# Additional tensor-engine warm-up matmuls inside the first weight chunk of the opening projection group

A Trainium2 kernel in Tile, reviewed for correctness before it was run.

## The reference

~~~python
import jax, jax.numpy as jnp
from jax import lax
import numpy as np
D_MODEL = 2048
BATCH = 1
SEQ = 256
DEPTH = 2
DEC_BATCH = 8
DEC_SEQ = 8
PAST_LEN = 2048
PAGE_SIZE = 128
N_AB_LAYERS = (DEPTH + 1) // 2
N_LRU_LAYERS = DEPTH // 2
CONV_W = 4
H_A = 8
DK_A = 128
DV_A = 128
H_B = 4
DK_B = 128
DV_B = 256
GLA_LOWRANK = 16
GLA_NORMALIZER = 16.0
W_LRU = D_MODEL
LRU_BLOCKS = 16
LRU_BW = W_LRU // LRU_BLOCKS
LRU_C = 8.0
CHUNK_A = 64
CHUNK_B = 16
KA = H_A * DK_A
VA = H_A * DV_A
KB = H_B * DK_B
VB = H_B * DV_B
AB_IN = 2 * KA + VA + 2 * H_A + VA + 2 * KB + VB + GLA_LOWRANK + VB
AB_OUT = VA + VB
EPS = 1e-6
kernel_name = 'hybrid_gdn_gla_rglru_step'
def _rmsnorm(x, g):
    xf = x.astype(jnp.float32)
    y = xf * lax.rsqrt(jnp.mean(xf * xf, axis=-1, keepdims=True) + EPS)
    return (y * g.astype(jnp.float32)).astype(x.dtype)
def _l2norm(x):
    xf = x.astype(jnp.float32)
    return xf * lax.rsqrt(jnp.sum(xf * xf, axis=-1, keepdims=True) + EPS)
def _causal_conv(x, buf, w, b=None):
    K = w.shape[0]
    T = x.shape[1]
    xp = jnp.concatenate([buf.astype(x.dtype), x], axis=1)
    y = xp[:, 0:T] * w[0]
    for j in range(1, K):
        y = y + xp[:, j:j + T] * w[j]
    if b is not None:
        y = y + b
    return y, xp[:, T:]
def _to_chunks(a, C):
    B, T = a.shape[0], a.shape[1]
    N = -(-T // C)
    a = jnp.pad(a, [(0, 0), (0, N * C - T)] + [(0, 0)] * (a.ndim - 2))
    a = a.reshape((B, N, C) + a.shape[2:])
    return jnp.transpose(a, (1, 0, 3, 2) + tuple(range(4, a.ndim)))
def _from_chunks(o, T):
    N, B, H, C, D = o.shape
    return jnp.transpose(o, (1, 0, 3, 2, 4)).reshape(B, N * C, H, D)[:, :T]
def _gated_delta_rule(q, k, v, g, beta, S0):
    T = q.shape[1]
    DV = v.shape[-1]
    C = min(CHUNK_A, T)
    q, k, v, g, beta = [_to_chunks(a.astype(jnp.float32), C) for a in (q, k, v, g, beta)]
    G = jnp.cumsum(g, axis=-1)
    incl = jnp.tril(jnp.ones((C, C), bool))
    strict = jnp.tril(jnp.ones((C, C), bool), -1)
    diff = G[..., :, None] - G[..., None, :]
    decay = jnp.where(incl, jnp.exp(jnp.where(incl, diff, 0.0)), 0.0)
    kb = k * beta[..., None]
    A = jnp.where(strict, jnp.einsum('nbhid,nbhjd->nbhij', kb, k) * decay, 0.0)
    rhs = jnp.concatenate([v * beta[..., None], kb * jnp.exp(G)[..., None]], axis=-1)
    sol = lax.linalg.triangular_solve(A + jnp.eye(C, dtype=jnp.float32), rhs,
                                      left_side=True, lower=True, unit_diagonal=True)
    u, w = sol[..., :DV], sol[..., DV:]
    qk = jnp.einsum('nbhid,nbhjd->nbhij', q, k) * decay
    qg = q * jnp.exp(G)[..., None]
    def step(S, inp):
        qg_c, k_c, u_c, w_c, G_c, qk_c = inp
        v_new = u_c - jnp.einsum('bhck,bhkv->bhcv', w_c, S)
        o = jnp.einsum('bhck,bhkv->bhcv', qg_c, S) + jnp.einsum('bhij,bhjv->bhiv', qk_c, v_new)
        g_last = G_c[..., -1]
        k_dec = k_c * jnp.exp(g_last[..., None] - G_c)[..., None]
        S = S * jnp.exp(g_last)[..., None, None] + jnp.einsum('bhck,bhcv->bhkv', k_dec, v_new)
        return S, o
    S, o = lax.scan(step, S0.astype(jnp.float32), (qg, k, u, w, G, qk))
    return _from_chunks(o, T), S
def _gla(q, k, v, gk, S0):
    T = q.shape[1]
    C = min(CHUNK_B, T)
    q, k, v, gk = [_to_chunks(a.astype(jnp.float32), C) for a in (q, k, v, gk)]
    Bc = jnp.cumsum(gk, axis=-2)
    incl = jnp.tril(jnp.ones((C, C), bool))
    qg = q * jnp.exp(Bc)
    A = jnp.where(incl, jnp.einsum('nbhik,nbhjk->nbhij', qg, k * jnp.exp(-Bc)), 0.0)
    intra = jnp.einsum('nbhij,nbhjv->nbhiv', A, v)
    def step(S, inp):
        qg_c, k_c, v_c, B_c, intra_c = inp
        o = jnp.einsum('bhck,bhkv->bhcv', qg_c, S) + intra_c
        b_last = B_c[..., -1, :]
        k_dec = k_c * jnp.exp(b_last[..., None, :] - B_c)
        S = S * jnp.exp(b_last)[..., None] + jnp.einsum('bhck,bhcv->bhkv', k_dec, v_c)
        return S, o
    S, o = lax.scan(step, S0.astype(jnp.float32), (qg, k, v, Bc, intra))
    return _from_chunks(o, T), S
def _ab_split_points():
    sizes = [2 * KA + VA, H_A, H_A, VA, KB, KB, VB, GLA_LOWRANK, VB]
    return [int(s) for s in np.cumsum(sizes)[:-1]]
def _ab_mixer(x, S_a, conv_a, S_b, w_in, conv_w, a_log, dt_bias, norm_a, w_lr, b_lr, norm_b, w_out):
    B, T, _ = x.shape
    f32 = jnp.float32
    proj = jnp.einsum('btd,de->bte', x, w_in)
    qkv, b_raw, a_raw, z_a, q_b, k_b, v_b, lr_b, z_b = jnp.split(proj, _ab_split_points(), axis=-1)
    qkv, new_conv_a = _causal_conv(qkv, conv_a, conv_w)
    qkv = jax.nn.silu(qkv)
    q_a, k_a, v_a = jnp.split(qkv, [KA, 2 * KA], axis=-1)
    q_a = _l2norm(q_a.reshape(B, T, H_A, DK_A)) * (DK_A ** -0.5)
    k_a = _l2norm(k_a.reshape(B, T, H_A, DK_A))
    v_a = v_a.reshape(B, T, H_A, DV_A)
    beta = jax.nn.sigmoid(b_raw.astype(f32))
    g = -jnp.exp(a_log.astype(f32)) * jax.nn.softplus(a_raw.astype(f32) + dt_bias.astype(f32))
    o_a, S_a_new = _gated_delta_rule(q_a, k_a, v_a, g, beta, S_a)
    o_a = _rmsnorm(o_a.astype(x.dtype), norm_a) * jax.nn.silu(z_a.reshape(B, T, H_A, DV_A))
    q_b = q_b.reshape(B, T, H_B, DK_B) * (DK_B ** -0.5)
    k_b = k_b.reshape(B, T, H_B, DK_B)
    v_b = v_b.reshape(B, T, H_B, DV_B)
    gk = jax.nn.log_sigmoid((jnp.einsum('btr,rk->btk', lr_b, w_lr) + b_lr).astype(f32)) / GLA_NORMALIZER
    o_b, S_b_new = _gla(q_b, k_b, v_b, gk.reshape(B, T, H_B, DK_B), S_b)
    o_b = _rmsnorm(o_b.astype(x.dtype), norm_b) * jax.nn.silu(z_b.reshape(B, T, H_B, DV_B))
    o = jnp.concatenate([o_a.reshape(B, T, VA), o_b.reshape(B, T, VB)], axis=-1)
    return jnp.einsum('bte,ed->btd', o, w_out), S_a_new, new_conv_a, S_b_new
def _lru_mixer(x, h0, conv_buf, w_in, conv_w, conv_b, w_a, b_a, w_x, b_x, lam, w_out, reset_first):
    B, T, _ = x.shape
    f32 = jnp.float32
    xb, gate = jnp.split(jnp.einsum('btd,de->bte', x, w_in), 2, axis=-1)
    xc, new_buf = _causal_conv(xb, conv_buf, conv_w, conv_b)
    xh = xc.reshape(B, T, LRU_BLOCKS, LRU_BW)
    r = jax.nn.sigmoid((jnp.einsum('btnc,ncd->btnd', xh, w_a).reshape(B, T, W_LRU) + b_a).astype(f32))
    i = jax.nn.sigmoid((jnp.einsum('btnc,ncd->btnd', xh, w_x).reshape(B, T, W_LRU) + b_x).astype(f32))
    log_a = -LRU_C * r * jax.nn.softplus(-lam.astype(f32))
    a = jnp.exp(log_a)
    mult = jnp.sqrt(-jnp.expm1(2.0 * log_a))
    if reset_first:
        mult = mult.at[:, 0].set(1.0)
    bx = mult * i * xc.astype(f32)
    def step(h, inp):
        a_t, b_t = inp
        h = a_t * h + b_t
        return h, h
    hT, hs = lax.scan(step, h0.astype(f32), (jnp.swapaxes(a, 0, 1), jnp.swapaxes(bx, 0, 1)))
    y = jnp.swapaxes(hs, 0, 1).astype(x.dtype) * jax.nn.silu(gate)
    return jnp.einsum('btw,wd->btd', y, w_out), hT, new_buf
def _trunk(x, st_delta, st_dconv, st_gla, st_lru, st_lconv, ab_norm, ab_w_in, ab_conv_w, ab_a_log,
           ab_dt_bias, ab_norm_a, ab_gla_w_lr, ab_gla_b_lr, ab_norm_b, ab_w_out, lru_norm, lru_w_in,
           lru_conv_w, lru_conv_b, lru_w_a, lru_b_a, lru_w_x, lru_b_x, lru_lambda, lru_w_out,
           final_norm, reset_first):
    n_delta, n_dconv, n_gla, n_lru, n_lconv = [], [], [], [], []
    for l in range(DEPTH):
        j = l // 2
        if l % 2 == 0:
            h = _rmsnorm(x, ab_norm[j])
            y, sa, ca, sb = _ab_mixer(h, st_delta[j], st_dconv[j], st_gla[j], ab_w_in[j], ab_conv_w[j],
                                      ab_a_log[j], ab_dt_bias[j], ab_norm_a[j], ab_gla_w_lr[j],
                                      ab_gla_b_lr[j], ab_norm_b[j], ab_w_out[j])
            n_delta.append(sa)
            n_dconv.append(ca)
            n_gla.append(sb)
        else:
            h = _rmsnorm(x, lru_norm[j])
            y, hl, cl = _lru_mixer(h, st_lru[j], st_lconv[j], lru_w_in[j], lru_conv_w[j], lru_conv_b[j],
                                   lru_w_a[j], lru_b_a[j], lru_w_x[j], lru_b_x[j], lru_lambda[j],
                                   lru_w_out[j], reset_first)
            n_lru.append(hl)
            n_lconv.append(cl)
        x = x + y
    return (_rmsnorm(x, final_norm), jnp.stack(n_delta), jnp.stack(n_dconv), jnp.stack(n_gla),
            jnp.stack(n_lru), jnp.stack(n_lconv))
def setup_inputs(seed: int = 0) -> dict:
    key = jax.random.key(seed)
    ks = iter(jax.random.split(key, 32))
    f32 = jnp.float32
    def nrm(shape, scale):
        return jax.random.normal(next(ks), shape, f32) * scale
    NA, NL = N_AB_LAYERS, N_LRU_LAYERS
    out_scale = 0.5
    x_prompt = nrm((BATCH, SEQ, D_MODEL), 1.0)
    x_sample = nrm((DEC_BATCH, DEC_SEQ, D_MODEL), 1.0)
    state_delta = nrm((NA, DEC_BATCH, H_A, DK_A, DV_A), DK_A ** -0.5)
    state_delta_conv = nrm((NA, DEC_BATCH, CONV_W - 1, 2 * KA + VA), 1.0)
    state_gla = nrm((NA, DEC_BATCH, H_B, DK_B, DV_B), 0.1)
    state_lru = nrm((NL, DEC_BATCH, W_LRU), 0.5)
    state_lru_conv = nrm((NL, DEC_BATCH, CONV_W - 1, W_LRU), 1.0)
    ab_norm = 1.0 + nrm((NA, D_MODEL), 0.02)
    ab_w_in = nrm((NA, D_MODEL, AB_IN), D_MODEL ** -0.5)
    ab_conv_w = nrm((NA, CONV_W, 2 * KA + VA), CONV_W ** -0.5)
    ab_a_log = jnp.log(jax.random.uniform(next(ks), (NA, H_A), f32, 1.0, 16.0))
    dt = jnp.exp(jax.random.uniform(next(ks), (NA, H_A), f32, float(np.log(1e-3)), float(np.log(1e-1))))
    ab_dt_bias = dt + jnp.log(-jnp.expm1(-dt))
    ab_norm_a = 1.0 + nrm((NA, DV_A), 0.02)
    ab_gla_w_lr = nrm((NA, GLA_LOWRANK, KB), GLA_LOWRANK ** -0.5)
    ab_gla_b_lr = nrm((NA, KB), 0.01)
    ab_norm_b = 1.0 + nrm((NA, DV_B), 0.02)
    ab_w_out = nrm((NA, AB_OUT, D_MODEL), AB_OUT ** -0.5 * out_scale)
    lru_norm = 1.0 + nrm((NL, D_MODEL), 0.02)
    lru_w_in = nrm((NL, D_MODEL, 2 * W_LRU), D_MODEL ** -0.5)
    lru_conv_w = nrm((NL, CONV_W, W_LRU), CONV_W ** -0.5)
    lru_conv_b = nrm((NL, W_LRU), 0.01)
    lru_w_a = nrm((NL, LRU_BLOCKS, LRU_BW, LRU_BW), LRU_BW ** -0.5)
    lru_b_a = nrm((NL, W_LRU), 0.01)
    lru_w_x = nrm((NL, LRU_BLOCKS, LRU_BW, LRU_BW), LRU_BW ** -0.5)
    lru_b_x = nrm((NL, W_LRU), 0.01)
    u = jax.random.uniform(next(ks), (NL, W_LRU), f32, 0.9, 0.999)
    s = u ** (1.0 / LRU_C)
    lru_lambda = jnp.log(s) - jnp.log1p(-s)
    lru_w_out = nrm((NL, W_LRU, D_MODEL), W_LRU ** -0.5 * out_scale)
    final_norm = 1.0 + nrm((D_MODEL,), 0.02)
    return {'x_prompt': x_prompt, 'x_sample': x_sample,
            'state_delta': state_delta, 'state_delta_conv': state_delta_conv, 'state_gla': state_gla,
            'state_lru': state_lru, 'state_lru_conv': state_lru_conv,
            'ab_norm': ab_norm, 'ab_w_in': ab_w_in, 'ab_conv_w': ab_conv_w, 'ab_a_log': ab_a_log,
            'ab_dt_bias': ab_dt_bias, 'ab_norm_a': ab_norm_a, 'ab_gla_w_lr': ab_gla_w_lr,
            'ab_gla_b_lr': ab_gla_b_lr, 'ab_norm_b': ab_norm_b, 'ab_w_out': ab_w_out,
            'lru_norm': lru_norm, 'lru_w_in': lru_w_in, 'lru_conv_w': lru_conv_w, 'lru_conv_b': lru_conv_b,
            'lru_w_a': lru_w_a, 'lru_b_a': lru_b_a, 'lru_w_x': lru_w_x, 'lru_b_x': lru_b_x,
            'lru_lambda': lru_lambda, 'lru_w_out': lru_w_out, 'final_norm': final_norm}
def reference(x_prompt, x_sample, state_delta, state_delta_conv, state_gla, state_lru, state_lru_conv,
              ab_norm, ab_w_in, ab_conv_w, ab_a_log, ab_dt_bias, ab_norm_a, ab_gla_w_lr, ab_gla_b_lr,
              ab_norm_b, ab_w_out, lru_norm, lru_w_in, lru_conv_w, lru_conv_b, lru_w_a, lru_b_a,
              lru_w_x, lru_b_x, lru_lambda, lru_w_out, final_norm):
    weights = (ab_norm, ab_w_in, ab_conv_w, ab_a_log, ab_dt_bias, ab_norm_a, ab_gla_w_lr, ab_gla_b_lr,
               ab_norm_b, ab_w_out, lru_norm, lru_w_in, lru_conv_w, lru_conv_b, lru_w_a, lru_b_a,
               lru_w_x, lru_b_x, lru_lambda, lru_w_out, final_norm)
    Bp = x_prompt.shape[0]
    f32 = jnp.float32
    z_delta = jnp.zeros((N_AB_LAYERS, Bp, H_A, DK_A, DV_A), f32)
    z_dconv = jnp.zeros((N_AB_LAYERS, Bp, CONV_W - 1, 2 * KA + VA), x_prompt.dtype)
    z_gla = jnp.zeros((N_AB_LAYERS, Bp, H_B, DK_B, DV_B), f32)
    z_lru = jnp.zeros((N_LRU_LAYERS, Bp, W_LRU), f32)
    z_lconv = jnp.zeros((N_LRU_LAYERS, Bp, CONV_W - 1, W_LRU), x_prompt.dtype)
    y_prompt, p_delta, p_dconv, p_gla, p_lru, p_lconv = _trunk(
        x_prompt, z_delta, z_dconv, z_gla, z_lru, z_lconv, *weights, True)
    y_sample, s_delta, s_dconv, s_gla, s_lru, s_lconv = _trunk(
        x_sample, state_delta, state_delta_conv, state_gla, state_lru, state_lru_conv, *weights, False)
    return (y_prompt, y_sample, p_delta, p_dconv, p_gla, p_lru, p_lconv,
            s_delta, s_dconv, s_gla, s_lru, s_lconv)
_drawn_inputs = setup_inputs
def setup_inputs(seed=0):
    import zlib
    import numpy as np
    out = dict(_drawn_inputs(seed))
    spreads = {}
    factors = {'ab_norm_a': 27.199,
     'ab_gla_b_lr': 8.0,
     'ab_norm_b': 31.427,
     'lru_norm': 2.743,
     'lru_b_a': 37.626,
     'lru_b_x': 24.082,
     'final_norm': 7.971,
     'lru_conv_b': 3.117}
    for name, (base, spread) in spreads.items():
        noise = np.random.default_rng([zlib.crc32(name.encode()), seed]).standard_normal(out[name].shape)
        drawn = base * np.exp(spread * noise) if base else spread * noise
        out[name] = __import__('jax').numpy.asarray(drawn.astype(out[name].dtype))
    for name, factor in factors.items():
        out[name] = (out[name] * factor).astype(out[name].dtype)
    return out
~~~

## The kernel before

This version passed the check below.

Parts that the change does not touch are left out, as marked.

~~~python
from contextlib import ExitStack
import concourse.bass as bass
import concourse.tile as tile
from concourse import mybir
from concourse._compat import with_exitstack
F32 = mybir.dt.float32
F32R = mybir.dt.float32r
U32 = mybir.dt.uint32
AF = mybir.ActivationFunctionType
OP = mybir.AluOpType
PSUM = bass.MemoryType.PSUM
P = 128
D = 2048
KT = D // P
TP = 256
TS = 64
NT = TP + TS
NB = 8
EPS = 1e-6
HA = 8
HB = 4
C_QKV, C_B, C_A, C_ZA = 0, 3072, 3080, 3088
C_QB, C_KB, C_VB, C_LR, C_ZB = 4112, 4624, 5136, 6160, 6176
XW = 3 + TP + NB * 11
XA = TP + 9 * 11
LAG = 0
ENG = ()
WARM = 7
NEAR = 8
HP = 10
HE = 50
KEPT = 8
# ... lines 33 to 36 left out
QS = 128 ** -0.5
HELD = {(14, 15): (3,), (14, 21): (0, 2), (14, 27): (4,), (14, 33): (1,)}
WAITS = {
# ... lines 40 to 66 left out
def hybrid_step(ctx, tc, x_cols, x_rows, w_head, w_dense, w_small, w_lr, w_gate, par_a, par_b, par_c, gains, last_gain,
# ... lines 68 to 71 left out
    bt_d = nc.dram_tensor("bt_scratch", (4, P, P), F32, kind="Internal").ap()
    bd_d = nc.dram_tensor("bd_scratch", (16, 4, 32, 32), F32, kind="Internal").ap()
    xd_d = nc.dram_tensor("xd_scratch", (16, 4, 32, 32), F32, kind="Internal").ap()
    kt_d = nc.dram_tensor("kt_scratch", (4, 32, 4, P), F32, kind="Internal").ap()
    wv_d = nc.dram_tensor("wv_scratch", (4, 32, 4, P), F32, kind="Internal").ap()
    vk_d = nc.dram_tensor("vk_scratch", (2, 32, 4, 3 * P), F32, kind="Internal").ap()
    xt_d = nc.dram_tensor("xt_scratch", (4, P, P), F32, kind="Internal").ap()
    const = ctx.enter_context(tc.tile_pool(name="const", bufs=1))
    wpool = ctx.enter_context(tc.tile_pool(name="wpool", bufs=1))
    xpool = ctx.enter_context(tc.tile_pool(name="xpool", bufs=1))
    opool = ctx.enter_context(tc.tile_pool(name="opool", bufs=1))
    psum = ctx.enter_context(tc.tile_pool(name="psum", bufs=1, space=PSUM))
    def bank(name):
        return psum.tile([P, 512], F32, name=name, tag="bg", bufs=4)
    def bank4(name):
        return psum.tile([P, 4, P], F32, name=name, tag="bg", bufs=4)
# ... lines 88 to 106 left out
    def behind(i):
        tc.add_manual_dep(i.ins, marks[-1].name, mybir.DependencyInfo(
            mybir.DependencyClass.NoSync, mybir.DependencyReason.DATA), reason="issue_after")
    def order(i, j):
        tc.add_manual_dep(i.ins, getattr(j, "ins", j).name, mybir.DependencyInfo(
            mybir.DependencyClass.NoSync, mybir.DependencyReason.DATA), reason="issue_after")
    def slot(n_lo=1):
# ... lines 114 to 116 left out
        if len(marks) > LAG:
            m = marks[-1 - LAG]
            for i in traced[k0:]:
                if i.engine.name in ENG:
                    tc.add_manual_dep(i, m.name, mybir.DependencyInfo(
# ... lines 122 to 131 left out
    ident = const.tile([P, P], F32, name="ident")
    umask = const.tile([P, P], F32, name="umask")
    slmask = const.tile([P, P], F32, name="slmask")
    u8mask = const.tile([P, P], F32, name="u8mask")
    sl8mask = const.tile([P, P], F32, name="sl8mask")
    ones = const.tile([P, P], F32, name="ones")
    u32mask = const.tile([P, P], F32, name="u32mask")
    cm = const.tile([P, 4, P], F32, name="cm")
    rm8 = const.tile([P, 8], F32, name="rm8")
    rm4 = const.tile([P, 4], F32, name="rm4")
    bm16 = const.tile([P, 16], F32, name="bm16")
    seg = const.tile([P, NT], F32, name="seg")
    mhalf = const.tile([P, 16], F32, name="mhalf")
    rr = const.tile([P, 3], F32, name="rr")
    rb0 = const.tile([P, NT], F32, name="rb0")
    rb1 = const.tile([P, NT], F32, name="rb1")
    pa = const.tile([P, 24, 28], F32, name="pa")
    pb = const.tile([P, 16, 43], F32, name="pb")
    pc = const.tile([P, 7], F32, name="pc")
    clam = const.tile([P, 16], F32, name="clam")
    nclam = const.tile([P, 16], F32, name="nclam")
    sm = const.tile([P, NT + P], F32, name="sm")
    em = const.tile([P, 2], F32, name="em")
    nlow = const.tile([P, 2], F32, name="nlow")
    ones_r = const.tile([P, P], F32R, name="ones_r")
    sl_r = const.tile([P, P], F32R, name="sl_r")
    far = const.tile([P, P], F32, name="far")
    far8 = const.tile([P, P], F32, name="far8")
    gth = const.tile([P, 20], F32R, name="gth")
    gtl = const.tile([P, 20], F32R, name="gtl")
    soft = const.tile([P, 36], F32, name="soft")
    gt = soft[:, :20]
    beta = const.tile([P, 20], F32, name="beta")
    es = const.tile([P, 120], F32, name="es")
    gcum = const.tile([P, 20], F32, name="gcum")
    gend = const.tile([P, 16], F32, name="gend")
    ebs = const.tile([P, 4, 8], F32, name="ebs")
    dta = const.tile([P, 2, 8], F32, name="dta")
    xh = [xpool.tile([P, NT], F32R, name=f"xh{k}") for k in range(KT)]
    xl = [xpool.tile([P, NT], F32R, name=f"xl{k}") for k in range(KT)]
    ob = [opool.tile([P, 4, NT], F32, name=f"ob{k}") for k in range(4)]
# ... lines 173 to 178 left out
    def load_chunk(i, engs=None):
# ... lines 180 to 182 left out
        t = wpool.tile([P, 2, 512], F32, name="wst", tag="wst", bufs=3)
# ... lines 184 to 190 left out
    def load_first():
        for i in range(3):
            t = wst[i] = wpool.tile([P, 2, 512], F32, name="wst", tag="wst", bufs=3)
# ... lines 194 to 199 left out
    def split_first():
        h, l = [wpool.tile([P, 512], F32R, name=n, tag=n, bufs=6) for n in ("wh", "wl")]
# ... lines 202 to 207 left out
    def split_chunk(i, a):
# ... lines 209 to 211 left out
        if k >= KT - KEPT + 6:
            h, l = [fin["w"].tile([P, 512], F32R, name=f"{n}{k}") for n in ("wh", "wl")]
        else:
            h = wpool.tile([P, 512], F32R, name="wh", tag="wh", bufs=6)
            l = wpool.tile([P, 512], F32R, name="wl", tag="wl", bufs=6)
# ... lines 217 to 220 left out
    def run_last(g):
        accs = [psum.tile([P, 512], F32, name="acc", tag="acc", bufs=4) for _ in range(4)]
# ... lines 223 to 227 left out
        def product(f, k, cols):
            fs = slice(f * P, (f + 1) * P)
            for w, x, j in parts(k):
                mm = pe.matmul(accs[f][:, cols], w[:, fs], x[:, cols], start=(k == 0 and j == 0),
                               stop=(k == KT - 1 and j == 2), skip_group_check=True)
            marks.append(mm.ins)
        for kc in range(8):
# ... lines 235 to 262 left out
            behind(mm)
        out = [t.rearrange("p f t -> p (f t)") for t in env["hs"]]
        outs = [(t[:, :4 * n].rearrange("p (f t) -> p f t", f=4), t[:, 4 * n:].rearrange("p (f t) -> p f t", f=4))
                for t in out]
        late = iter(range(KT - KEPT, KT))
        def run(c):
            for _ in range(c):
                k = next(late)
                for w, x, j in parts(k):
                    mm = pe.matmul(turned, x[:, first], w, start=False, stop=(k == KT - 1 and j == 2),
                                   skip_group_check=True)
                marks.append(mm.ins)
        sums = fin["w"].tile([P, 2], F32, name="fsums")
        with tc.issue_after(fin["last"].ins):
            act.activation(sums[:, 0:1], ones[:, 0:1], AF.Sqrt)
        run(1)
        ps = psum.tile([P, 2, P], F32, name="fsp", tag="bg", bufs=4)
        for c, a in enumerate((P, NT - P)):
            behind(pe.matmul(ps[:, c, 0:1], fin["sqa"][:, a:a + P], ones[:, 0:1], start=(c == 0), stop=True,
                             skip_group_check=True))
        root(rr[:, 0:2], ps[:, 0:2, 0])
        with tc.issue_after(fin["last"].ins):
            for f in (2, 3):
                gain(f, P, NT)
        run(2)
        rows = bank("frow")
        for c, a in ((0, 0), (1, TS)):
            behind(pe.transpose(rows[:, a:a + P], rr[:, c:c + 1].to_broadcast([P, P]), ident))
        def scale(m, half, rows, f0=0, f1=4, eng=sp):
            a, b = ((P, NT), (0, P))[half]
            o = outs[m][half][:, f0:f1]
            dve.tensor_mul(o, ob[m][:, f0:f1, a:b], rows[:, None, :b - a].to_broadcast([P, f1 - f0, b - a]))
            at = half * 4 * n
            eng.dma_start(y_cols[m, :, at + f0 * (b - a):at + f1 * (b - a)], o)
        ps = bank("fss")
        behind(pe.matmul(ps[:, 0:1], fin["sqa"][:, first], ones[:, 0:1], start=True, stop=True))
        dve.tensor_scalar(sums[:, 0:1], ps[:, 0:1], 1.0 / D, EPS, op0=OP.mult, op1=OP.add)
        run(KEPT - 3)
        for m in range(4):
            scale(m, 0, rows)
        act.activation(fin["sq"].rearrange("p f t -> p (f t)")[:, :512], turned, AF.Square,
                       accum_out=sums[:, 1:2])
        act.activation(rr[:, 2:3], sums[:, 1:2], AF.Sqrt, scale=1.0 / D, bias=sums[:, 0:1])
        dve.reciprocal(rr[:, 2:3], rr[:, 2:3])
        row = psum.tile([P, 512], F32, name="frs", tag="acc", bufs=4)
        pe.transpose(row[:, :P], rr[:, 2:3].to_broadcast([P, P]), ident)
        o = out[3][:, 4 * n:]
        dve.scalar_tensor_tensor(o, turned, rr[:, 2:3], fin["gr"], op0=OP.mult, op1=OP.mult)
        act.dma_start(y_cols[3, :, 4 * n:], o)
        for m in range(2):
            scale(m, 1, row)
        scale(2, 1, row, 0, 2)
        scale(2, 1, row, 2, 4, act)
    def ahead(i):
        return () if i == 0 else (i + 1,) if i < 4 else (5, 6) if i == 4 else (i + 2,)
    def run_group(g, hook=None, n_lo=1):
        if g["before"]:
            g["before"]()
        accs = [psum.tile([P, 512], F32, name="acc", tag="acc", bufs=4) for _ in range(4)]
        for kc in range(8):
            i = pos[0]
            pos[0] += 1
            if i < NEAR:
                load_chunk(i + 3)
            def product(f, a, parts=(0, 1, 2)):
                k = 2 * kc + a
                h, l = whl[i, a]
                fs = slice(f * P, (f + 1) * P)
                o = accs[f][:, :NT]
                for j in parts:
                    mm = pe.matmul(o, (h, h, l)[j][:, fs], (xh, xl, xh)[j][k], start=(k == 0 and j == 0),
                                   stop=(k == KT - 1 and j == 2))
                marks.append(mm.ins)
                for t in HELD.get((chunks[i][0], 8 * kc + 2 * f + a), ()):
                    for x in held[t]:
                        order(x, mm)
            if i == 0:
                for j in range(3):
                    for f in range(4):
                        product(f, 0, (j,))
            for f in range(4):
                if hook:
                    hook(kc, f)
                for a in range(2):
                    if 0 < i < 3:
                        product((2 * f + a) % 4, f // 2)
                    elif i or a:
                        product(f, a)
                    if a == 0:
                        slot(n_lo)
                if f == 1 and i >= NEAR:
                    for c in range(i + (3 if i == NEAR else 4), i + 5):
                        load_chunk(c)
                if kc == 7 and f == 0 and hasattr(g["evac"], "late"):
                    g["evac"].late()
                if kc == 7:
                    with tc.high_priority(offset=HE):
                        g["evac"](f, accs[f])
                if f % 2 == 0:
                    with tc.high_priority(offset=HP):
                        for c in ahead(i):
                            if c < 5:
                                with tc.issue_after(env["xs"][2 * i + 1].ins):
                                    split_chunk(c, f // 2)
                            else:
                                split_chunk(c, f // 2)
                slot(n_lo)
        if g["after"]:
            g["after"]()
    def softplus_small(ws, out, x, shape, nm):
        u, s, s2 = [ws.tile(shape, F32, name=nm + n, tag=nm + n) for n in ("u", "s", "s2")]
        act.activation(u, x, AF.Abs)
        i = act.activation(u, u, AF.Exp, scale=-1.0)
        dve.tensor_scalar(s, u, 2.0, None, op0=OP.add)
        dve.reciprocal(s, s)
        dve.tensor_mul(s, s, u)
        dve.tensor_mul(s2, s, s)
        dve.scalar_tensor_tensor(out, s2, 17.0 / 15, s2, op0=OP.add, op1=OP.mult)
        for n in (13, 11, 9, 7, 5, 3):
            dve.scalar_tensor_tensor(out, out, 17.0 / n, s2, op0=OP.add, op1=OP.mult)
        dve.scalar_tensor_tensor(out, out, 17.0, s, op0=OP.add, op1=OP.mult)
        dve.tensor_scalar(u, x, 0.0, 17.0 / 2, op0=OP.max, op1=OP.mult)
        dve.tensor_add(out, out, u)
        return i
    def spread_rows(ps, r):
        for c in range(3):
            a = min(c * P, NT - P)
            behind(pe.transpose(ps[:, a:a + P], r[:, c:c + 1].to_broadcast([P, P]), ident))
    def token_sums(ps, sq, start, stop):
        n = sq.shape[1]
        for c in range((n + P - 1) // P):
            a = min(c * P, n - P)
            behind(pe.matmul(ps[:, c, :], sq[:, a:a + P], ones, start=start and c == 0, stop=stop,
                             skip_group_check=True))
    def root(r, sums):
        dve.tensor_scalar(r, sums, 1.0 / D, EPS, op0=OP.mult, op1=OP.add)
        pool.tensor_tensor(r, r, mhalf[:r.shape[0], :r.shape[1]], OP.pow)
    def row_from(sums, out, nm):
        root(rr, sums)
        yield from wait("row_rstd.2")
        row = bank(nm + "row")
        spread_rows(row, rr)
        yield from wait("row_rstd.3")
        act.activation(out, row[:, :NT], AF.Copy)
    def row_rstd(sq, out, nm):
        ps = bank4(nm + "ps")
        token_sums(ps, sq, True, True)
        yield from wait("row_rstd.1")
        yield from row_from(ps[:, 0:3, 0], out, nm)
    def samp(t, lo_=256):
        return t[:, lo_:lo_ + TS].rearrange("p (b t) -> p b t", b=NB)
    def evac_padded(xp, acc, rb):
        s = xp[:, 259:XW].rearrange("p (b u) -> p b u", u=11)
        dve.tensor_mul(xp[:, 3:259], xp[:, 3:259] if acc is None else acc[:, :256], rb[:, :256])
        dve.tensor_mul(s[:, :, 3:11], s[:, :, 3:11] if acc is None else samp(acc), samp(rb))
        return xp, s
    def weave(*gens):
        live = list(gens)
        while live:
# ... lines 422 to 442 left out
    def conv_state_out(ws, slab_, out):
        stc = ws.tile([P, 4, 27], F32, name="stc", tag="stc", bufs=1)
# ... lines 445 to 451 left out
    start_p = tc.tile_pool(name="start", bufs=1, side="right")
    start = start_p.__enter__()
    smw = start.tile([P, KT, 32], F32, name="smw")
# ... lines 455 to 462 left out
    def slab():
        return env["keep"].tile([P, 4, XA], F32, name="slab", tag="slab", bufs=1)
# ... lines 465 to 467 left out
    def evac_conv_a(slot_name, half, part):
# ... lines 469 to 474 left out
        def late():
            if part < 2 and half:
                until("gd")
            p_ = env["keep"] if part == 0 else env["lay0b"]
            st["t"] = p_.tile([P, 4, TP], F32, name="qkv", tag=("QP", "KP", "VP")[part], bufs=2)
            env[slot_name, half] = st["t"]
        first = not (half or part)
        def evac(f, acc):
# ... lines 483 to 494 left out
            def taps():
# ... lines 496 to 499 left out
                y = ws.tile([P, XW], F32, name="yc", tag="yc", bufs=2)
# ... lines 501 to 515 left out
        def after():
            tails.append(conv_state_out(env["ws"], st["p"], dconv[:, st["ft"]:st["ft"] + 4, :]))
            if part == 2 and half == 0:
                hi.append(later(lambda: lo.append(delta_half(0))))
            if part == 0 and half == 1:
                hi.append(later(lambda: lo.extend([delta_half(1), delta_sample()])))
        evac.late = late
# ... lines 523 to 532 left out
    def small_work():
# ... lines 534 to 543 left out
        ts_ = ws.tile([P, 3, 32], F32, name="ts_", tag="ts_")
# ... lines 545 to 548 left out
        arg = ws.tile([P, 36], F32, name="ar", tag="ar")
        ar = arg[:, :20]
        dt = ws.tile([P, 20], F32, name="dt", tag="dt")
        al = ws.tile([P, 20], F32, name="al", tag="al")
# ... lines 553 to 572 left out
        gm = ws.tile([P, 5, 16], F32, name="gm", tag="gm")
# ... lines 574 to 618 left out
    def quad_a(q, ws, nbuf):
        U = q.U
        t = lambda nm, shape=[P, 4, P], bufs=nbuf, tag=None: ws.tile(shape, F32, name=nm, tag=tag or nm, bufs=bufs)
# ... lines 622 to 645 left out
        if q.n == 32:
            ug = ws.tile([P, 2, 4, P], F32R, name="ug", tag="ab", bufs=1)
            ug = [ug[:, i] for i in range(2)]
        else:
            ug = [ws.tile([P, 4, P], F32R, name="ug", tag="qm", bufs=2) for _ in range(2)]
# ... lines 651 to 662 left out
        if q.late:
            ps = summed(ones_r, "gr")
            q.eg = t("eg", bufs=q.nbuf, tag="lg" if q.n == 32 else "eg")
            for u in range(U):
# ... lines 667 to 714 left out
    def invert32(ws, first):
        n, U = 32, 8
        ab = ws.tile([P, n, n], F32, name="ab", tag="ab")
        xi = ws.tile([P, n, 8], F32, name="xi", tag="xi")
        tmp = ws.tile([P, 80], F32, name="tmp", tag="tmpi")
        xt = ws.tile([P, 8, n], F32, name="xt", tag="xt")
# ... lines 721 to 739 left out
    def invert(ws, n_units, n):
        nb = P // n
        parts = nb * n_units
        ab = ws.tile([parts, n, n], F32, name="ab", tag="ab")
        xi = ws.tile([parts, n, n], F32, name="xi", tag="xi")
        xt = ab
        tmp = ws.tile([parts, n * n // 4], F32, name="tmp", tag="tmpi")
# ... lines 747 to 763 left out
    def load_inv(q, ws):
# ... lines 765 to 768 left out
        else:
            q.xt = ws.tile([P, 4, P], F32, name="XT", tag="XT")
# ... lines 771 to 773 left out
    def quad_out(q, ws, po, u0, U, dst, dst_cols):
        so = ws.tile([P, 4], F32, name="so", tag="so", bufs=2)
        for u in range(U):
            j = ws.tile([P, P], F32, name="junk", tag="junk", bufs=1)
# ... lines 778 to 781 left out
        on = ws.tile([P, 4, P], F32, name="on", tag=q.on_tag, bufs=q.nbuf if q.on_tag == "lg" else 1)
# ... lines 783 to 789 left out
    def quad_front(qs, x, x2, pt, xt, xc):
# ... lines 791 to 800 left out
        bank8 = lambda name: psum.tile([P, 8, 64], F32, name=name, tag="bg", bufs=4)
# ... lines 802 to 833 left out
    def quad_b(q, ws, half, c):
        t = lambda nm, shape=[P, 4, P], bufs=1: ws.tile(shape, F32, name=nm, tag=nm, bufs=bufs)
        U = 4
        S = env.get(("S", half))
# ... lines 838 to 853 left out
        wv = ws.tile([P, 4, P], F32, name="wv", tag="X", bufs=1)
# ... lines 855 to 864 left out
        if c == 0:
            S = ob[2][:, :, 0:P]
# ... lines 867 to 875 left out
    def delta_half(half):
        with tc.tile_pool(name=f"gdn{half}", bufs=1, side="right", reuse_waits="tile") as ws:
# ... lines 878 to 882 left out
            xc = ws.tile([P, 8, 32], F32, name="xc", tag="X", bufs=1)
            xt = ws.tile([P, 8, P], F32, name="XT", tag="XT")
# ... lines 885 to 888 left out
            z = ws.tile([P, 8, 96], F32, name="xz", tag="ab", bufs=1)
            pool.memset(z, 0.0)
            pt = [ws.tile([P, 4, 64], F32, name="xp", tag=tag) for tag in ("xi", "xt")]
# ... lines 892 to 899 left out
    def delta_sample():
        with tc.tile_pool(name="gdns", bufs=1, side="right", reuse_waits="tile") as ws:
            q = quad_sample()
            t = lambda nm, shape=[P, 4, P], bufs=1: ws.tile(shape, F32, name=nm, tag=nm, bufs=bufs)
            sts = {}
            def load(u):
                st = ws.tile([P, 2, 8, P], F32, name="st", tag="ST", bufs=2)
# ... lines 907 to 927 left out
            for pr in range(2):
# ... lines 929 to 958 left out
                wv = ws.tile([P, 4, P], F32, name="wv", tag="pt", bufs=1)[:, :2]
# ... lines 960 to 965 left out
                so = ws.tile([P, 2, 2], F32, name="so", tag="so", bufs=2)
                for v in range(2):
                    for a in range(2):
                        j = ws.tile([P, P], F32, name="junk", tag="junk", bufs=1)
# ... lines 970 to 977 left out
                on = ws.tile([P, 2, P], F32, name="on", tag="bt", bufs=1)
# ... lines 979 to 998 left out
    def sample_states(first, last):
        ws = env["upd"]
        def fetch(name, src, off, n, w, bufs):
            t = ws.tile([P, n, w], F32, name=name, tag=name, bufs=bufs)
# ... lines 1003 to 1005 left out
        def parts(t, name, n, w, *cols):
            h = ws.tile([P, n, w], F32R, name=name + "h", tag=name + "h", bufs=1)
            o = ws.tile([P, n, w], F32R, name=name + "p", tag=name + "p", bufs=2)
# ... lines 1009 to 1033 left out
        def state_in(j):
            if j >= last:
                return
            if j < 16:
                st = ws.tile([P, 8, P], F32, name="ust", tag="ust", bufs=5)
                behind(sp.dma_start(st.rearrange("p (e b) v -> p e b v", e=2), pair(state_delta, j)))
                raw["s", j] = raw["s", j + 1] = st
            else:
                u, r = divmod(j - 16, 4)
                hb, h = r % 2, 2 * u + r // 2
                st = ws.tile([P, 4, 256], F32, name="ugt", tag="ust", bufs=5)
                behind(sp.dma_start(st, state_gla[h, :, 4 * hb:4 * hb + 4, :]))
                raw["s", j] = st
        def products(n, w, k, v):
            ps = [psum.tile([P, n, w], F32, name="usn", tag="bg", bufs=4) for _ in range(4)]
# ... lines 1049 to 1120 left out
    def evac_plain(tag, slot_name, idx, smp, scale=None):
        st = {}
        def late():
            until(("a", 1) if idx else ("b", 0))
            p_ = env["keep"] if tag == "QP" else env["lay0b"]
            st["t"] = p_.tile([P, 4, TP], F32, name="gp", tag=tag, bufs=2)
# ... lines 1127 to 1139 left out
    def gla_out(ws, po, n, dst, par="", prompt=True):
        so = ws.tile([P, 1], F32, name="gso", tag="gso" + par, bufs=2)
        j = ws.tile([P, 256], F32, name="gjunk", tag="gjunk" + par, bufs=1)
# ... lines 1143 to 1146 left out
        on = ws.tile([P, 256], F32, name="gon", tag="gon" + par, bufs=1)
# ... lines 1148 to 1158 left out
    def gla_decays():
        yield from wait("gla_decays.8")
        gk = env["gk"] = env["lay0b"].tile([P, 4, NT], F32, name="gk")
# ... lines 1162 to 1195 left out
    def gla_head(h, ws):
        qs16, kns, krs = env["qs16"], env["kns"], env["krs"]
        par = str(h % 2)
        t = lambda nm, shape, bufs=1: ws.tile(shape, F32, name=nm, tag=nm + par, bufs=bufs)
# ... lines 1200 to 1265 left out
        S = t("gS", [P, 256])
# ... lines 1267 to 1301 left out
    def gla():
        qs16, kns, krs = env["qs16"], env["kns"], env["krs"]
        first_p, first = opened("glst", "right")
        def state(pool_, h):
            st = pool_.tile([P, 8, 256], F32, name="st", tag="ST", bufs=1 if pool_ is first else 2)
# ... lines 1307 to 1309 left out
        with tc.tile_pool(name="glap", bufs=1, side="right", reuse_waits="tile") as ws:
            for h in (0, 2):
                yield from weave(gla_head(h, ws), gla_head(h + 1, ws))
        with tc.tile_pool(name="glas", bufs=1, side="right", reuse_waits="tile") as ws:
            t = lambda nm, shape, bufs=1: ws.tile(shape, F32, name=nm, tag=nm, bufs=bufs)
# ... lines 1315 to 1358 left out
    def evac_gate(idx, dst):
        st = {}
        def late():
# ... lines 1362 to 1373 left out
            st["z"] = (p_.tile([P, 4, TP], F32, name="zp", tag=tag, bufs=2), zs)
# ... lines 1375 to 1416 left out
    def evac_res(m):
        st = {}
        def before():
            def load():
                st["x0"] = env["ws2"].tile([P, 4, NT], F32, name="x0r", tag="x0r", bufs=1)
# ... lines 1422 to 1430 left out
        def sumsq():
            ws = env["ws2"]
            sq = ws.tile([P, 4, NT], F32, name="sq", tag="sq", bufs=1)
            act.activation(sq, ob[m], AF.Square)
            yield from wait("evac_res_sumsq.1")
            if m == 0:
                env["sqa"] = ws.tile([P, NT], F32, name="sqa", tag="sqa", bufs=1)
                dve.tensor_reduce(env["sqa"], sq.rearrange("p f t -> p t f"), axis=mybir.AxisListType.X, op=OP.add)
            else:
                s1 = ws.tile([P, NT], F32, name="sq1", tag="sq1", bufs=1)
# ... lines 1441 to 1454 left out
    def evac_lru(m):
# ... lines 1456 to 1459 left out
        def late():
            if m >= 2:
                until(("s", m - 2))
            st["x"] = env["ws2"].tile([P, 4, NT], F32, name="xc", tag="xc", bufs=2)
        def evac(f, acc):
# ... lines 1465 to 1471 left out
            def taps():
                y = ws.tile([P, XW], F32, name="yc", tag="yc", bufs=2)
# ... lines 1474 to 1488 left out
        def scan_work():
            ws = env["ws2"]
            xc = st["x"]
            w = ws.tile([P, 2, 4, P], F32, name="wax", tag="wax", bufs=1)
            sp.dma_start(w, w_gate[m])
            yield from wait("scan_work.1")
            wh = ws.tile([P, 2, 4, P], F32R, name="waxh", tag="waxh", bufs=1)
            wl = ws.tile([P, 2, 4, P], F32R, name="waxl", tag="waxl", bufs=1)
            xch = ws.tile([P, 4, NT], F32R, name="xch", tag="th")
            xcl = ws.tile([P, 4, NT], F32R, name="xcl", tag="aa")
# ... lines 1499 to 1508 left out
            rr = ws.tile([P, 4, NT], F32, name="rr", tag="rr")
            ii = ws.tile([P, 4, NT], F32, name="ii", tag="ii")
# ... lines 1511 to 1520 left out
            th = ws.tile([P, 4, NT], F32, name="th", tag="th")
            aa = ws.tile([P, 4, NT], F32, name="aa", tag="aa")
# ... lines 1523 to 1539 left out
            t8 = ws.tile([P, 4, 8], F32, name="t8", tag="t8")
# ... lines 1541 to 1552 left out
            ht = ws.tile([P, 4, 9], F32, name="ht", tag="ht")
# ... lines 1554 to 1575 left out
            hs = env["hs"][m]
            for f in range(4):
                dve.tensor_mul(hs[:, f, :], hs[:, f, :], z[:, f, :])
                if f % 2:
                    yield from wait("evac_gate2_apply.2")
            env["done"].add(("y", m))
        def after():
            lo.append(apply())
        evac.late = late
        return None, evac, after
    for m in range(4):
        add(evac_gate2(m))
    fin = {}
    def evac_fin(m):
        def evac(f, acc, a=0, b=NT):
            x = ob[m][:, f, a:b]
            added = dve.tensor_add(x, acc[:, a:b], x)
            if m == 3:
                sq = fin["sq"][:, f, a:b]
                i = act.activation(sq, x, AF.Square)
                with tc.issue_after(added.ins):
                    for e in (f - 1, f)[f == 0:1 + (f == 3)]:
                        dve.tensor_add(fin["sqa"][:, a:b], fin["sqa"][:, a:b], fin["sq"][:, e, a:b])
                if f > 1:
                    with tc.issue_after(i.ins):
                        gain(f - 2, a, b)
                if f == 3:
                    fin["last"] = i
        def gain(f, a, b):
            x = ob[3][:, f, a:b]
            return scaled(x, x, pb[:, 12 + f, 42:43])
        def work():
            sq = fin["sq"]
            act.activation(sq, ob[m], AF.Square)
            yield from wait("evac_fin_work.1")
            dve.tensor_add(sq[:, 0:2], sq[:, 0:2], sq[:, 2:4])
            yield from wait("evac_fin_work.2")
            if m:
                dve.tensor_add(sq[:, 0], sq[:, 0], sq[:, 1])
                dve.tensor_add(fin["sqa"], fin["sqa"], sq[:, 0])
            else:
                dve.tensor_add(fin["sqa"], sq[:, 0], sq[:, 1])
            yield from wait("evac_fin_work.3")
            for f in range(4):
                scaled(ob[m][:, f, :], ob[m][:, f, :], pb[:, 4 * m + f, 42:43])
                yield from wait("evac_fin_work.4")
        def after():
            if m < 3:
                tails.append(work())
            else:
                drain(tails)
                fin["gain"] = gain
        return None, evac, after
    for m in range(4):
        add(evac_fin(m))
    gcol = const.tile([P, KT], F32, name="gcol")
    pbk = const.tile([P, 3], F32, name="pbk")
    load_x(sp, 0, 1)
    act.dma_start(gcol, gains)
    load_first()
    load_x(sp, 6, 2)
    dve.memset(ones, 1.0)
    dve.memset(mhalf, -0.5)
    pool.iota(seg, pattern=[[1, NT]], base=0, channel_multiplier=-1, allow_small_or_imprecise_dtypes=True)
    dve.tensor_scalar(ident, seg[:, :P], 0.0, None, op0=OP.is_equal)
    fb = start.tile([P, 3, P], F32, name="fb")
    for i, pat in enumerate(([[1, 16], [0, 8]], [[1, 4], [0, 32]], [[0, 2], [1, 8], [0, 8]])):
        pool.iota(fb[:, i, :], pattern=pat, base=0, channel_multiplier=0, allow_small_or_imprecise_dtypes=True)
    pool.iota(cm, pattern=[[-1, 4], [0, 4], [1, 4], [0, 8]], base=0, channel_multiplier=0,
              allow_small_or_imprecise_dtypes=True)
    row = start.tile([P, 3], mybir.dt.int32, name="row")
    pool.iota(row, pattern=[[0, 3]], base=0, channel_multiplier=1)
    low = start.tile([P, 2], mybir.dt.int32, name="low")
    dve.tensor_copy(low, row[:, 0:2])
    pool.iota(bm16, pattern=[[1, 16]], base=0, channel_multiplier=0, allow_small_or_imprecise_dtypes=True)
    act.activation(start.tile([P, 1], F32, name="table"), mhalf[:, 0:1], AF.Copy)
    warm = bank("warm")
    for _ in range(WARM):
        pe.matmul(warm[:, :P], ones, ones, start=True, stop=True)
    def x_tile(k):
        env["xs"][k] = split_x(ob[k // 4][:, k % 4, :], k, gcol[:, k:k + 1])
    same = start.tile([P, P], F32, name="same")
    def masks():
        pool.tensor_scalar(umask, seg[:, :P], 0.0, None, op0=OP.is_ge)
        pool.tensor_scalar(slmask, seg[:, :P], 0.0, None, op0=OP.is_lt)
        pool.memset(seg, 1.0)
        pool.memset(seg[:, :TP:16], 0.0)
        pool.memset(seg[:, TP::8], 0.0)
        pool.tensor_scalar(cm, cm, 0.0, None, op0=OP.is_equal)
        for i, n in enumerate((3, 5, 3)):
            dve.tensor_scalar(row[:, i:i + 1], row[:, i:i + 1], n, 7 if i == 2 else None,
                               op0=OP.logical_shift_right, **(dict(op1=OP.bitwise_and) if i == 2 else {}))
        dve.tensor_copy(pbk, row)
        for i, n in enumerate((1, 0)):
            dve.tensor_scalar(low[:, i:i + 1], low[:, i:i + 1], n, 1, op0=OP.logical_shift_right, op1=OP.bitwise_and)
        dve.tensor_copy(nlow, low)
        dve.tensor_scalar(nlow, nlow, -1.0, None, op0=OP.mult)
        yield from wait("masks.1")
        pool.tensor_scalar(rm8, bm16[:, 0:8], pbk[:, 2:3], None, op0=OP.is_equal)
        pool.tensor_scalar(bm16, bm16, pbk[:, 0:1], None, op0=OP.is_equal)
        pool.tensor_add(rm4, rm8[:, 0:4], rm8[:, 4:8])
        pool.tensor_add(em, rm4[:, 0::2], rm4[:, 1::2])
        yield from wait("masks.2")
        def times(out, i, mask):
            dve.scalar_tensor_tensor(out, fb[:, i, :], pbk[:, i:i + 1], mask, op0=OP.is_equal, op1=OP.mult)
        times(u8mask, 0, umask)
        times(sl8mask, 0, slmask)
        times(u32mask, 1, umask)
        yield from wait("masks.3")
        dve.tensor_copy(ones_r, ones)
        act.activation(sl_r, slmask, AF.Copy)
        dve.tensor_scalar(far, umask, 1.0, 1e30, op0=OP.subtract, op1=OP.mult)
        dve.tensor_scalar(far8, u8mask, 1.0, 1e30, op0=OP.subtract, op1=OP.mult)
    def tables():
        yield from wait("tables.2")
        for work in ([(pa, par_a)], [(smw, w_small)], [(pc, par_c), (dta, head_rows)], [(pb, par_b)]):
            for out, in_ in work:
                behind(sp.dma_start(out, in_))
            yield from wait("tables.1")
    def start_work():
        yield from wait("start_work.8")
        yield from masks()
        tails.append(tables())
        yield from wait("start_work.1")
        ss = start.tile([P, 3, 2], F32, name="xss")
        junk = start.tile([P, D // 2], F32, name="xjunk")
        tok = []
        for i in range(8):
            if i < 6:
                t = start.tile([P, D // 2], F32, name="xtok", tag="xtok", bufs=3)
                tok.append(t)
                a = min(i // 2 * P, NT - P)
                behind(sp.dma_start(t, x_rows[a:a + P, i % 2 * (D // 2):(i % 2 + 1) * (D // 2)]))
            if i > 1:
                j = i - 2
                behind(act.activation(junk, tok[j], AF.Square, accum_out=ss[:, j // 2, j % 2:j % 2 + 1]))
            yield from wait("start_work.9")
        yield from wait("start_work.2")
        dve.tensor_add(rr, ss[:, :, 0], ss[:, :, 1])
        yield from row_from(rr, rb0, "r0")
        behind(dve.tensor_mul(smw, smw, gcol[:, :, None].to_broadcast([P, KT, 32])))
        pool.memset(same, 0.0)
        sp.dma_start(xt_d.rearrange("u p c -> p u c"), same[:, None, :].to_broadcast([P, 4, P]))
        yield from wait("start_work.5")
    lows = split_first()
    x_tile(0)
    for fn in lows:
        fn()
    for k in range(1, 4):
        with tc.issue_after(env["xs"][k - 1].ins):
            x_tile(k)
            split_chunk(k // 2, k % 2)
    hi.append(start_work())
    def hook0(kc, f):
        if f == 0 and kc < 4:
            load_x(sp, 8 + 2 * kc, 2)
        if f % 2 and 0 < kc < 7:
            k = 2 * (kc + 1) + f // 2
            x_tile(k)
    def opened(name, side="left"):
        p_ = tc.tile_pool(name=name, bufs=1, side=side, reuse_waits="tile")
# ... lines 1737 to 1742 left out
    for nm in ("Q", "K", "V"):
        env["SMP" + nm] = ws0.tile([P, 4, 4, 2, 16], F32, name="smp" + nm)
    lay0b_p, lay0b = opened("lay0b")
    env["lay0b"] = lay0b
    env["SMPQB"] = lay0b.tile([P, 4, TS], F32, name="smpqb")
    env["SMPKB"] = lay0b.tile([P, 4, TS], F32, name="smpkb")
    env["SMPVB"] = lay0b.tile([P, 8, TS], F32, name="smpvb")
    for nm in ("qs16", "kns", "krs"):
        env[nm] = lay0b.tile([P, 4, TS], F32, name=nm)
    env["lr3"] = [p_.tile([P, 4, TP], dt, name="lr3", tag=tag, bufs=2)
                  for p_, tag, dt in ((ws0, "QP", F32), (lay0b, "KP", F32R))]
    env["zs"] = [ws0.tile([P, 4, TS], F32, name=f"zs{i}") for i in range(2)]
# ... lines 1755 to 1764 left out
    def early_split(src, flag, g=None):
# ... lines 1766 to 1770 left out
        def hook(kc, f):
            if f % 2 == 0 and kc:
                k = 2 * (kc - 1) + f // 2
                if flag(k) in env["done"]:
                    one(k)
        def rest(kc, f):
            if f % 2 == 0 and kc < 7:
                one(2 * (kc + 1) + f // 2)
        return one, hook, rest
# ... lines 1780 to 1806 left out
    env["hs"] = [keep.tile([P, 4, NT], F32, name=f"hs{m}") for m in range(4)]
# ... lines 1808 to 1820 left out
    fin["sqa"] = fw.tile([P, NT], F32, name="fsqa")
    fin["w"] = fw
    fin["gr"] = fw.tile([P, 512], F32, name="fgr")
# ... lines 1824 to 1835 left out
_OUTS = [("y_cols", (4, 128, 4 * NT)), ("p_delta", (8, 128, 128)), ("p_gla", (4, 128, 256)),
         ("s_delta", (8, 128, 8, 128)), ("s_gla", (4, 128, 8, 256)), ("dconv", (128, 24, 27)),
         ("lconv", (128, 16, 27)), ("lru_out", (128, 16, 9))]
def _laid_out(v):
# ... lines 1840 to 1847 left out
    return dict(
# ... lines 1849 to 1853 left out
        w_lr=np.tile(np.pad(v["ab_gla_w_lr"][0], ((0, 16), (0, 0))), (3, 1))[:80],
# ... lines 1855 to 1865 left out
def kernel(**inputs):
# ... lines 1867 to 1873 left out
    for name, a in _laid_out({n: _np.asarray(a) for n, a in inputs.items()}).items():
        a = _np.ascontiguousarray(a)
        arrays[f"in_{name}_dram"] = a
        args.append(nc.dram_tensor(f"in_{name}_dram", a.shape, _mybir.dt.from_np(a.dtype), kind="ExternalInput").ap())
    for name, shape in _OUTS:
        args.append(nc.dram_tensor(f"out_{name}_dram", shape, F32, kind="ExternalOutput").ap())
# ... lines 1880 to 1894 left out
~~~

## The change

The kernel already issues seven throwaway matmuls to bring the tensor engine's clock up before the first projection. This change adds four more inside the first chunk's products, between the second and third feature slices of the first split term. They multiply an all-ones fp32r tile by itself into the existing warm-up PSUM bank and are pinned behind the last real product with `behind`. The aim is to keep the array busy while the next operands arrive, without touching the accumulators.

~~~diff
--- before.py
+++ after.py
@@ -338,8 +338,11 @@
                         order(x, mm)
             if i == 0:
                 for j in range(3):
                     for f in range(4):
+                        if j == 0 and f == 2:
+                            for _ in range(4):
+                                behind(pe.matmul(env["warm"][:, :P], ones_r, ones_r, start=True, stop=True))
                         product(f, 0, (j,))
             for f in range(4):
                 if hook:
                     hook(kc, f)
@@ -1651,8 +1654,9 @@
     act.activation(start.tile([P, 1], F32, name="table"), mhalf[:, 0:1], AF.Copy)
     warm = bank("warm")
     for _ in range(WARM):
         pe.matmul(warm[:, :P], ones, ones, start=True, stop=True)
+    env["warm"] = warm
     def x_tile(k):
         env["xs"][k] = split_x(ob[k // 4][:, k % 4, :], k, gcol[:, k:k + 1])
     same = start.tile([P, P], F32, name="same")
     def masks():
~~~

## The check

The check is the build for the chip, then a run in the instruction-level simulator with its race detector on. The run must end, and the outputs must be finite and agree with the reference within bounds. The ways it can end:

A. it passes
B. a data race: two accesses to the same memory (SBUF, PSUM or DRAM) that nothing orders, a PSUM bank conflict among them
C. a semaphore race: a wait that different increments can meet, or an increment or clear that is not ordered with a wait and can change what the wait sees
D. deadlock or hang: instructions wait on each other for ever, whether the build finds the cycle, the simulator stops, or the run times out
E. NaN or inf turns up in an output or on the way
F. wrong values: finite, but they differ from the reference by more than the check allows
G. a read of memory that was never written or still holds another tile's data, or an access out of bounds
H. the build refuses the kernel: no space, an operand or instruction that the hardware rules do not allow, or a check of the builder such as low-precision accumulation
I. the chip stops the program with an error

## The review, before the run

**Where and how often.** The new code sits under `if i == 0`, `j == 0 and f == 2`. The chunk counter `pos[0]` is global, so this runs once and issues four matmuls. They follow `product(0, 0, (0,))` and `product(1, 0, (0,))` in program order.

**Operand `ones_r`: least trusted.** `ones_r` is a separate const tile, not a view of `ones`. The early code fills only `ones`, with `dve.memset(ones, 1.0)`. The only visible write of `ones_r` is `dve.tensor_copy(ones_r, ones)` in `masks()`.

`masks()` is a generator, so none of its body is traced until something advances it. `start_work()` does so through `yield from masks()`, after its own `wait("start_work.8")`. `hi.append(start_work())` only queues that generator. The copy also stands behind `masks.1`, `masks.2` and `masks.3`.

Queued work advances in `slot(n_lo)`. For `i == 0` the nest `for j in range(3): for f in range(4)` runs completely before the `for f in range(4)` loop that holds the first `slot`. No `slot` call separates group entry from the new matmuls. The hook comes later too, and `hook0` only loads and splits x.

The four matmuls are therefore traced before any write of `ones_r`. Dependencies follow trace order, so there is no read-after-write edge to the copy. At best the later copy gets a write-after-read edge and must wait for these matmuls. Tile also gives a tile its slot at its first write, so at this read `ones_r` has no written contents and possibly no address. If an address is given anyway, the simulator's memory there is NaN.

That the result is discarded does not make the operand read legal. The original loop avoids this by using `ones`, whose memset precedes it. A rescue would need a hidden early write of `ones_r` or hidden draining of `hi` before group 0. Nothing shown suggests either, and with a hidden early write the copy inside `masks()` would be redundant.

**Warm bank.** `warm = bank("warm")` takes one of four `bg` slots, and `env["warm"]` holds the same tile. The later `bg` users shown, such as `row_from` in `start_work`, are traced after these matmuls. No fifth `bg` allocation is visible in between, so the slot is not yet reused. The four `acc` and four `bg` banks fill the eight PSUM banks as before. Safe.

**Accumulation bits.** Each added matmul has `start=True`. The Trainium skill's "PSUM — Partial Sum Buffer" page says this clears written-bits only in the output's own bank and quadrants. The open groups are in the `acc` banks, so their partial sums survive. Nothing reads the warm result. Safe.

**Ordering and deadlock.** `behind` uses `marks[-1].name`. Two products have already appended marks, so the list is not empty. The edge points backward on the same engine and adds no cycle of its own. No hand-written semaphore is added. A build-time stall could arise only from the missing first write of `ones_r`.

**Shapes and dtypes.** Both operands are [128,128] fp32r, a type the existing products already pair. The output is 128 fp32 columns, within one bank. Safe.

**Numerics.** The output is never evacuated. NaN would stay in the warm bank unless the simulator objects on the way.

**Names.** `env` already exists, since `x_tile` uses `env["xs"]`. `env["warm"]` is set before the first group runs. Safe.

Chances: A 0.04, B 0.02, C 0.01, D 0.05, E 0.08, F 0.01, G 0.72, H 0.06, I 0.01.

Forecast: G.

## The result

The version read memory that it had not written, or went out of bounds.

~~~text
RuntimeError: Attempt to read data for sbuf tensor ones_r_94 (id: 30) accessed memory that's uninitialized
~~~

## The repair

A later version passed the same check. Against the failing version:

~~~diff
--- before.py
+++ after.py
@@ -334,20 +334,20 @@
                                    stop=(k == KT - 1 and j == 2))
                 marks.append(mm.ins)
                 for t in HELD.get((chunks[i][0], 8 * kc + 2 * f + a), ()):
                     for x in held[t]:
                         order(x, mm)
             if i == 0:
                 for j in range(3):
                     for f in range(4):
                         if j == 0 and f == 2:
-                            for _ in range(4):
-                                behind(pe.matmul(env["warm"][:, :P], ones_r, ones_r, start=True, stop=True))
+                            for _ in range(2):
+                                behind(pe.matmul(env["warm"][:, :P], ones, ones, start=True, stop=True))
                         product(f, 0, (j,))
             for f in range(4):
                 if hook:
                     hook(kc, f)
                 for a in range(2):
                     if 0 < i < 3:
                         product((2 * f + a) % 4, f // 2)
                     elif i or a:
                         product(f, a)
~~~

## Why

**The fault.** The change adds these lines to `product`'s caller for the first chunk:

`for _ in range(4):`
`behind(pe.matmul(env["warm"][:, :P], ones_r, ones_r, start=True, stop=True))`

Both operands are `ones_r`, a const tile of its own, allocated by `ones_r = const.tile([P, P], F32R, name="ones_r")`. It is not a view of `ones`. The only write of it in the printed code is `dve.tensor_copy(ones_r, ones)`, which sits in `masks()` after `masks.1`, `masks.2` and `masks.3`.

**Order of events.**
1. `dve.memset(ones, 1.0)` is traced. It fills `ones` only.
2. The seven original warm-up matmuls are traced on `ones`.
3. `hi.append(start_work())` creates and queues a generator. None of its body has been traced yet. That body waits at `start_work.8` and only then enters `masks()`.
4. The first group starts with `i == 0`. The loop `for j in range(3): for f in range(4)` runs in full before the loop that holds the first `slot(n_lo)` of this group. At `j == 0`, `f == 2` the four added matmuls are traced.
5. The write of `ones_r` is traced only later, when queued work is advanced.

Tile builds its read-after-write edges from accesses already traced. No write of `ones_r` existed at step 4, so the matmuls had nothing to wait for. `behind` does not help: it ties the matmul to `marks[-1]`, an earlier product on the tensor engine, and says nothing about `ones_r`. The matmul therefore reads the tile before it holds anything. The tool says so: "sbuf tensor ones_r_94 (id: 30) accessed memory that's uninitialized".

The message does not name the instruction. The version before the change passed with its other readers of `ones_r`, such as `summed(ones_r, "gr")`. The added matmuls are the only new readers.

**The repair.** It replaces `ones_r, ones_r` by `ones, ones`. This substitution removes the fault. `ones` is written by `dve.memset(ones, 1.0)`, traced before the seven original warm-up matmuls and so before the added ones, so each added matmul gets a real dependency on a real write. The seven original warm-up matmuls already read `ones` in this way. It is a cure, not a silenced check: the operand is now defined data.

The change from `range(4)` to `range(2)` has nothing to do with the fault. A single matmul on `ones_r` at that place would read the same unwritten tile, and four on `ones` would read written data (neither not-used variant was run). Why the count was halved is not shown.

The `behind` call, the place in the loop and the `warm` bank stay as they were, and the repaired version passes. They were not at fault. `env["warm"] = warm` also stays.

**Not settled.** Parts of `slot` and the definition of `wait` are left out, so the exact point at which `masks()` is first advanced cannot be counted. The run shows that it was too late. Writing `ones_r` beside the memset of `ones` should also cure the fault while keeping fp32r operands (not run). Whether the added matmuls gain any time is not shown.

## On a chip

Probably little harm to the results: the matmuls would multiply whatever bytes lie in `ones_r` into the `warm` bank, which no printed line reads, and the Trainium skill's "PSUM — Partial Sum Buffer" page says a matmul that opens a group clears the written-bits of its own bank and quadrants and overwrites its outputs, which leaves the open `acc` groups alone. The operands would still be undefined data. This rests on that page and the code; nothing was run on a chip.

## The review in hindsight

The review named the cause and the letter. The step that decided it was to ask where `ones_r` is written instead of taking the name as a version of `ones`: "The only visible write of `ones_r` is `dve.tensor_copy(ones_r, ones)` in `masks()`."

It then followed the trace order. It noted that `hi.append(start_work())` only queues a generator, and that the `i == 0` nest finishes before the first `slot` of the group. It also declined to excuse the read because the product is thrown away: "That the result is discarded does not make the operand read legal."

It left open whether the unwritten tile would have an address at all. The run shows that the failure came as an uninitialized read, not as a stall in the build. The review had given that stall a small chance, which was reasonable. There is no real flaw in the argument.

## What to carry to other kernels

When a change adds a reader of an existing constant tile at an earlier place, find the line that writes that tile and check that it is traced before the new read. A write inside a queued generator is not traced when the generator is created. A scheduler that derives its waits from traced accesses will not hold a read back for a write traced later, and an ordering edge to some other instruction does not stand in for that write. Throwaway matmuls need defined operands too: the simulator refused the read although no printed line uses the result.
